# A change to a kernel

A Trainium2 kernel in raw Bass. Each change is traced through the code before it is run; then its result is given, and at the end why.

## The inputs

From the reference program:

~~~python
D_MODEL = 1024
BATCH = 1
SEQ = 512
DEPTH = 1
HEAD_DIM = 64
N_BRANCHES = 4
BRANCH_WIDTH = D_MODEL // 4
A_HEADS = BRANCH_WIDTH // HEAD_DIM
A_PATTERNS = ((128, 1), (512, 4), (2048, 16))
A_BLOCK = 128
B_HEADS = BRANCH_WIDTH // HEAD_DIM
B_LATENT = D_MODEL // 16
IDX_HEADS = 8
IDX_DIM = 32
TOPK_MAX = 256
TOPK_DIV = 4
Q_BLOCK = 128
C_HEADS = 4
C_KEY_DIM = 32
C_VAL_DIM = BRANCH_WIDTH // C_HEADS
C_GATE_RANK = 16
C_GATE_TAU = 16.0
C_CHUNK = 64
D_HEADS = 4
D_HEAD_SIZE = BRANCH_WIDTH // D_HEADS
D_DECAY_RANK = 16
D_ICLR_RANK = 16
D_GATE_RANK = 32
D_GN_EPS = 64e-5
D_IN_WIDTH = 3 * BRANCH_WIDTH + D_DECAY_RANK + D_ICLR_RANK + D_GATE_RANK
RPB_BUCKETS = 32
RPB_MAX_DIST = 2048
RPB_HEADS = A_HEADS + B_HEADS
MOE_GROUPS = 4
MOE_PER_GROUP = 8
MOE_EXPERTS = MOE_GROUPS * MOE_PER_GROUP
MOE_TOPK = 2
MOE_HIDDEN = 256
DN_ALPHA = (2 * DEPTH) ** 0.25
DN_BETA = (8 * DEPTH) ** -0.25
LN_EPS = 1e-5
IN_WIDTH = sum(w for _, w in IN_SPLITS)
DEPTH_2 = 2
GRID_W = 64
def setup_inputs(seed=0):
    out = dict(first_inputs(seed))
    for name, value in second_inputs(seed + 1).items():
        if name != "x":
            out[name + "_2"] = value
    return out
def setup_inputs(seed=0):
    import zlib
    import numpy as np
    out = dict(_drawn_inputs(seed))
    spreads = {}
    factors = {'b_kv_gain': 3.473,
     'c_norm_gain': 3.212,
     'd_w2': 3.517,
     'd_a0': 3.596,
     'd_k_k': 8.0,
     'd_k_a': 3.297,
     'd_gn_w': 4.162,
     'd_gn_b': 8.0,
     'router_g_bias': 6.278,
     'router_e_bias': 6.493,
     'norm_mem_g_2': 8.0,
     'ret_norm_g_2': 6.73,
     'pool_scale_2': 4.256,
     'na_q_norm_g_2': 8.0,
     'na_k_norm_g_2': 8.0,
     'na_rpb_2': 56.615,
     'mem_q_norm_g_2': 8.0,
     'mem_k_norm_g_2': 8.0,
     'norm_ffn_g_2': 2.965}
    for name, (base, spread) in spreads.items():
        noise = np.random.default_rng([zlib.crc32(name.encode()), seed]).standard_normal(out[name].shape)
        drawn = base * np.exp(spread * noise) if base else spread * noise
        out[name] = __import__('jax').numpy.asarray(drawn.astype(out[name].dtype))
    for name, factor in factors.items():
        out[name] = (out[name] * factor).astype(out[name].dtype)
    return out
~~~

## The kernel

This version passes the check below. Parts that the changes do not touch are left out, as marked.

~~~python
import math
from contextlib import ExitStack, contextmanager
import numpy as np
import concourse.bass as bass
from concourse import mybir
F32 = mybir.dt.float32
F32R = mybir.dt.float32r
ALU = mybir.AluOpType
ACT = mybir.ActivationFunctionType
AX = mybir.AxisListType
SEQ, D, FF, LAYERS, EXPERTS = 512, 1024, 2816, 2, 32
KT = D // 128
# ... lines 13 to 18 left out
STRIP = 896
# ... lines 20 to 38 left out
EARLY_GATES = (0, 3, 6, 9, 12)
EARLY = [u for u in range(4 * KT) if u % 16 in EARLY_GATES]
# ... lines 41 to 43 left out
CONST = {}
# ... lines 45 to 48 left out
KEPT = CONST["up_same"]
# ... lines 50 to 59 left out
NA_TABLE = 60
# ... lines 61 to 63 left out
        self.cleared_before, self.stages, self.together = ExitStack(), 0, None
class Order:
    def __init__(self, engine, sem):
        self.engine, self.sem, self.n = engine, sem, 0
# ... lines 68 to 71 left out
class Stream:
    def __init__(self, nc, ctx, dram):
# ... lines 74 to 79 left out
        self.split = ctx.enter_context(nc.semaphore("w_split"))
# ... lines 81 to 89 left out
        self.half = ctx.enter_context(nc.semaphore("w_half"))
# ... lines 91 to 97 left out
    def load(self, sp, upto=None):
# ... lines 99 to 123 left out
    def subtract(self, engine, upto=None):
# ... lines 125 to 160 left out
    with memory(k, w_hi=("r", SLOTS, CHUNK), w_lo=("r", SLOTS, CHUNK)) as (k.ws.hi, k.ws.lo):
# ... lines 162 to 164 left out
    with memory(k, xh=("r", KT, SEQ), xl=("r", KT, SEQ)) as (k.xh, k.xl):
        yield
class EarlyGates:
    def __init__(self, k, nc, ctx, first_chunk, tiles, banks, out):
        self.k, self.first, self.tiles, self.banks, self.out = k, first_chunk, tiles, banks, out
        self.loaded = [ctx.enter_context(nc.semaphore(f"gate_w_loaded{s}")) for s in range(2)]
        self.made = ctx.enter_context(nc.semaphore("gate_made"))
        self.copied = ctx.enter_context(nc.semaphore("gate_copied"))
        self.stored = [ctx.enter_context(nc.semaphore(f"gate_stored{s}")) for s in range(2)]
        self.rounded = ctx.enter_context(nc.semaphore("gate_rounded"))
        self.split = ctx.enter_context(nc.semaphore("gate_split"))
# ... lines 176 to 198 left out
    def fill(self, pe, n):
        for b in range(self.blocks, self.blocks + n):
            j, t = divmod(b, KT)
            if t == 0:
                pe.wait_ge(self.split, j + 1)
                if self.banks[j] in self.banks[:j]:
                    before = max(i for i in range(j) if self.banks[i] == self.banks[j])
                    pe.wait_ge(self.copied, before + 1)
            out, cols = self.k.bank[self.banks[j]][:, :], slice(128 * t, 128 * t + 128)
            hi, lo = self.hi[:, j % 2, cols], self.lo[:, j % 2, cols]
            pe.matmul(out, hi, self.k.xh[:, t, :], start=t == 0, stop=False)
            pe.matmul(out, hi, self.k.xl[:, t, :], start=False, stop=False)
            last = pe.matmul(out, lo, self.k.xh[:, t, :], start=False, stop=t == KT - 1)
            if t == KT - 1:
                last.then_inc(self.made, 1)
        self.blocks += n
    def copy(self, act, n, then_prepare=False):
        end = self.n_copied + n
        for j in range(self.n_copied, end):
            act.wait_ge(self.made, j + 1)
            if j >= 2:
                act.wait_ge(self.stored[j % 2], 16 * (j // 2))
            act.activation(self.rows[:, j % 2, :], self.k.bank[self.banks[j]][:, :], ACT.Copy).then_inc(self.copied, 1)
            self.n_copied = j + 1
            if then_prepare or j + 1 < end:
                self.prepare(act)
    def move(self, sp, n):
        for j in range(self.n_stored, self.n_stored + n):
            sp.wait_ge(self.copied, j + 1)
            sp.dma_start(self.out[j, :, :], self.rows[:, j % 2, :]).then_inc(self.stored[j % 2], 16)
            if j % 2 == 0 and j // 2 + 2 < self.tiles // 2:
                sp.wait_ge(self.split, j + 2)
                self.load(sp, j // 2 + 2)
        self.n_stored += n
# ... lines 233 to 243 left out
        with together(k, drained=drained), stage(k, *names) as out:
            yield out
        return
    block, held, sems = k.together
# ... lines 248 to 260 left out
def together(k, drained=False, met=False):
    nc = k.nc
    held, sems = ExitStack(), []
    with nc.Block(no_gpsimd_drain=not drained) as block:
        k.together = (block, held, sems)
        yield
        k.together = None
    k.cleared_before.close()
    clear(nc.sync, sems)
    if met:
        with nc.Block(no_gpsimd_drain=True):
            pass
        held.close()
    else:
        k.cleared_before = held
@contextmanager
def memory(k, **shapes):
    with ExitStack() as ctx:
        out = []
        for name, shape in shapes.items():
            dt = F32
            if shape[0] in ("r", "i"):
                dt, shape = (F32R if shape[0] == "r" else mybir.dt.int32), shape[1:]
            k.tensors += 1
            out.append(ctx.enter_context(k.nc.sbuf_tensor(f"{name}_{k.tensors}", [128, *shape], dt)))
        yield out[0] if len(out) == 1 else out
def const(k, name, rows=slice(0, 128)):
    if CONST[name] >= KEPT:
        return k.first_consts[rows, CONST[name] - KEPT:CONST[name] - KEPT + _widths[name]]
    return k.consts[rows, CONST[name]:CONST[name] + _widths[name]]
# ... lines 291 to 294 left out
        k.ws.load(sp, upto=1)
# ... lines 296 to 341 left out
def project(k, tiles, out, token_major, moving=None, n_moving=SEQ, first=None, aside=None, memory_aside=None,
            order=None, selection=None):
# ... lines 344 to 445 left out
    with memory(k, nrm=((13 if mean else 4), n)) as b:
        yield b[:, 0:2, :], b[:, 0:3, :], b[:, 3, :], b[:, 4, :] if mean else None, b[:, 5:13, :] if mean else None
def norm_programs(k, src, gain, bias, eps, mean, buffers, hi=None, lo=None, out=None, n=SEQ, loads=()):
# ... lines 449 to 455 left out
        for dst, from_dram in loads:
# ... lines 457 to 489 left out
    def vector(dve, summed, mean_ready, centred, squared, square_used, log_ready, rstd_ready, scaled,
               rounded, tile_done, order, loads_in):
        if mean:
# ... lines 493 to 495 left out
            for t in range(KT):
                dve.tensor_tensor(cent[:, t, :], src[:, t, :], mu, ALU.subtract).then_inc(centred, 1)
# ... lines 498 to 500 left out
        for i in range(KT + 1):
            if i < KT:
                if i >= 3:
                    dve.wait_ge(tile_done, i - 2)
                dve.tensor_tensor(y[:, i % 3, :], x[:, i, :], rstd, ALU.mult).then_inc(scaled, 1)
# ... lines 506 to 508 left out
            dve.wait_ge(scaled, t + 1)
            if out is not None:
                last = dve.tensor_scalar(out[:, t, :], y[:, t % 3, :], gain(t), bias(t), ALU.mult, ALU.add)
                if hi is not None:
                    last.then_inc(order, 1)
                    dve.wait_ge(order, t + 1)
# ... lines 515 to 541 left out
def merge(k, scale_residual, early, early_dram, tail):
    ws = k.ws
    late = [u for u in range(4 * KT) if u not in early]
    with memory(k, yh=("r", KT, SEQ), yl=("r", KT, SEQ), mh=("r", KT, SEQ), ml=("r", KT, SEQ), sig=(2, SEQ),
# ... lines 546 to 552 left out
        with stage(k, "gate_ready", "sigmoid_ready", "branch_ready", "banks_free", "branch_rounded", "merge_order",
# ... lines 554 to 568 left out
            def _(pe):
                for p in range(2):
                    pe.matmul(k.bank[4 + p][:, :], const(k, "blk64"), tail["y"][p], start=True, stop=True).then_inc(
# ... lines 572 to 599 left out
            def _(act):
# ... lines 601 to 618 left out
                for t in range(KT):
# ... lines 620 to 623 left out
                    act.activation(yh[:, t, :], k.yb[:, t, :], ACT.Copy).then_inc(rounded, 1)
# ... lines 625 to 658 left out
                    step(dve.tensor_tensor(y, y, tail["bonus"][p], ALU.add))
# ... lines 660 to 688 left out
def product_programs(k, tiles_in, hi, lo, scale_residual, banks, scaled=None):
    names = ("product_ready", "product_scaled", "product_added")
    ws = k.ws
    bank = [k.bank[b] for b in banks]
# ... lines 693 to 703 left out
    def vector(dve, dt, product_ready, product_scaled, product_added):
        dve.wait_ge(product_ready, dt + 1)
        if scaled is not None:
            if dt:
                dve.wait_ge(product_added, dt)
            dve.tensor_tensor(scaled, bank[dt % 2][:, :], k.rstd, ALU.mult).then_inc(product_scaled, 1)
            dve.wait_ge(product_scaled, dt + 1)
            dve.tensor_tensor(k.res[:, dt, :], k.res[:, dt, :], scaled, ALU.add).then_inc(product_added, 1)
# ... lines 712 to 715 left out
def root_programs(k, eps, sq, bank):
    names = ("squared", "square_used", "summed", "log_ready", "rstd_ready")
    def tensor(pe, squared, square_used, summed, log_ready, rstd_ready):
# ... lines 719 to 721 left out
        pe.matmul(bank[:, :], const(k, "ones"), sq[:, 1, :], start=False, stop=True).then_inc(summed, 1)
# ... lines 723 to 739 left out
def attention(k, units, outs, probt, strip_loads=(), gates=None, kept=None, shift=None, decays=None,
# ... lines 741 to 751 left out
    with memory(k, att_p=(6, SEQ), att_s=(6, 4)) as (prob, small), \
            stage(k, "scores_ready", "biased", "exp_ready", "probs_ready", "turned", "turned_copied", "unit_done",
                  "out_copied", "vector_order", *kept_names, *strip_names, *decay_names) as (
                block, scores_ready, biased, exp_ready, probs_ready, turned, turned_copied, unit_done, out_copied,
                order, *sems):
# ... lines 757 to 764 left out
        turn_bank = lambda i: k.bank[(first_score_bank + n_scores) % 8 + i % 2]
        out_bank = lambda p: k.bank[(first_score_bank + n_scores) % 8 + 2 + p % 2]
        @block.sync
        def _(sp):
            for s, (dst, src) in enumerate(strip_loads):
                if s >= 4:
                    sp.wait_ge(biased, last_of_strip[s - 4] + 1)
                sp.dma_start(dst, src).then_inc(strip_in[s % 4], 16)
# ... lines 773 to 777 left out
        def _(pe):
            if decays:
                decays["tensor"](pe, out_bank(1)).then_inc(gate_ready, 1)
            for s in range(steps + 3):
# ... lines 782 to 796 left out
                if 0 <= s - 2 < steps:
                    for v in (2 * s - 4, 2 * s - 3):
                        pe.wait_ge(probs_ready, v + 1)
                        if v >= 2:
                            pe.wait_ge(turned_copied, v - 1)
# ... lines 802 to 804 left out
                        last.then_inc(turned, 1)
                w = s - 3
                if w >= 0:
                    pe.wait_ge(turned_copied, 2 * w + 2)
# ... lines 809 to 822 left out
        def _(act):
# ... lines 824 to 832 left out
            for s in range(steps + 4):
# ... lines 834 to 852 left out
                if s < steps:
                    for i in (2 * s, 2 * s + 1):
                        u = units[i]
                        act.wait_ge(biased, i + 1)
                        if in_bank[i]:
                            act.wait_ge(turned, i - 5)
# ... lines 859 to 862 left out
                if 0 <= s - 2 < steps:
                    for v in (2 * s - 4, 2 * s - 3):
                        n = units[v]["n"]
                        act.wait_ge(turned, v + 1)
                        if s >= 4:
                            act.wait_ge(unit_done, s - 3)
                        act.activation(probt[:, v % 4, 0:n], turn_bank(v)[:, 0:n], ACT.Copy).then_inc(turned_copied, 1)
                w = s - 4
                if w >= 0 and w % 4 == 3:
                    act.wait_ge(unit_done, w + 1)
                    act.activation(outs[w // 4], out_bank(w // 4)[:, :], ACT.Copy).then_inc(out_copied, 1)
# ... lines 874 to 883 left out
        def _(dve):
# ... lines 885 to 887 left out
            for s in range(steps + 1):
# ... lines 889 to 907 left out
                if s < steps:
                    for i in (2 * s, 2 * s + 1):
# ... lines 910 to 916 left out
                        if i >= 6:
                            dve.wait_ge(turned, i - 5)
# ... lines 919 to 961 left out
def memory_rows(k, mem, scaled, gains, total):
# ... lines 963 to 975 left out
    def scalar(act, mem_in, mem_squared, mem_reduced, mem_summed, mem_log, mem_rstd_ready, mem_normed, mem_scaled0,
               mem_scaled1, mem_stored):
        act.wait_ge(mem_in, 16 * (1 + LAYERS))
        act.activation(scaled, mem, ACT.Square).then_inc(mem_squared, 1)
# ... lines 980 to 984 left out
        for t in range(KT):
            act.activation(scaled[:, t, :], mem[:, t, :], ACT.Copy, scale=gains[:, 0, t:t + 1]).then_inc(mem_scaled0, 1)
        act.wait_ge(mem_scaled0, KT)
        for t in range(KT):
            act.activation(mem[:, t, :], mem[:, t, :], ACT.Copy, scale=gains[:, 1, t:t + 1]).then_inc(mem_scaled1, 1)
    def tensor(pe, mem_in, mem_squared, mem_reduced, mem_summed, mem_log, mem_rstd_ready, mem_normed, mem_scaled0,
               mem_scaled1, mem_stored):
        pe.wait_ge(mem_reduced, 1)
        pe.matmul(k.bank[4][:, 0:256], const(k, "ones"), total, start=True, stop=True).then_inc(mem_summed, 1)
# ... lines 994 to 996 left out
    def vector(dve, mem_in, mem_squared, mem_reduced, mem_summed, mem_log, mem_rstd_ready, mem_normed, mem_scaled0,
               mem_scaled1, mem_stored):
        dve.wait_ge(mem_squared, 1)
        dve.tensor_reduce(total, scaled.rearrange("p t n -> p n t"), AX.X, ALU.add).then_inc(mem_reduced, 1)
# ... lines 1001 to 1006 left out
def first_selection(k, pj, work, ckv_work, top, select, kvt, gain):
# ... lines 1008 to 1012 left out
    tiles = [(score[:, i - 1, 0:128 * i + 128], top[:, i - 1, :], select[:, i - 1, 0:128 * i + 128]) for i in (1, 2, 3)]
# ... lines 1014 to 1037 left out
    def tensor(pe, j, product_copied, low_turned, low_copied, score_ready, rel_ready, rel_used, step_done, ckv_squared,
# ... lines 1039 to 1046 left out
        if j == SCORES + 2:
            pe.wait_ge(ckv_squared, 1)
            pe.matmul(k.bank[2][:, :], const(k, "blk64"), squares, start=True, stop=True).then_inc(ckv_summed, 1)
# ... lines 1050 to 1138 left out
        last = chunked(cum)[:, :, 63:64].to_broadcast([128, 8, 64])
# ... lines 1140 to 1152 left out
def mixers_ab(k, pj, av, bias_dram, select, kvt, decays):
    yb = k.yb
    kvt = kvt.rearrange("p (t n) -> p t n", n=128)
    with memory(k, strips=(4, STRIP), moved=(SEQ,)) as (strips, moved):
# ... lines 1157 to 1166 left out
        tiles = [slice(128 * t, 128 * t + 128) for t in range(4)]
# ... lines 1168 to 1188 left out
def mixers_cd(k, pj, av, cv, dec, qd, ki, ku, scratch):
# ... lines 1190 to 1192 left out
    R, K_, V = T1["dr"], T1["dk"], T1["dv"]
    gates = k.gates
# ... lines 1195 to 1197 left out
    ga = [k.first_consts[:, CONST[n] - KEPT:CONST[n] - KEPT + SEQ] for n in ("gla_mask", "reset64")]
    kk, at, bt = rs[0:2], rs[2:4], rs[4:6]
    bonus = [const(k, "reset128"), k.mats1[:, 0:SEQ]]
    tmp, tmp2 = wk[8], wk[9]
    bonus_terms = (bonus[0], tmp)
    rt, kt = pj[:, R:R + 2, :], pj[:, K_:K_ + 2, :]
# ... lines 1204 to 1206 left out
    tiles = [slice(128 * t, 128 * t + 128) for t in range(4)]
    vt = pj[:, 0:2, :].rearrange("p a (c n) -> p (a c) n", c=2)
    btt = pj[:, 2:4, :].rearrange("p a (c n) -> p (a c) n", c=2)
    ktt = pj[:, 4:6, :].rearrange("p a (c n) -> p (a c) n", c=2)
    turns = []
    for dst, src in ((vt, [pj[:, V + p, :] for p in range(2)]), (btt, bt), (ktt, [kt[:, 0, :], kt[:, 1, :]])):
# ... lines 1213 to 1221 stand in the diff
            grown = (up[:, 0, :], up[:, 1, :])
            shrunk = (cg[1], cw[1])
            shifted = (shift[:, :], lg[1])
            square_c = [att[:, p, :, :].rearrange("p a t -> p (a t)") for p in range(2)]
            rstd_c = [att[:, 2 + p, :, :].rearrange("p a t -> p (a t)") for p in range(2)]
            update_bank = lambda n: k.bank[1 + 2 * (n % 2) + n // 4][:, 256 * (n // 2 % 2):256 * (n // 2 % 2) + 256]
            att_bank = [k.bank[b] for b in (3, 4, 5, 0)]
            out_bank = [k.bank[b] for b in (5, 0)]
            low_rows = (slice(0, 16), slice(32, 48), slice(64, 96))
            with stage(k, "ku_turned", "ku_copied", "pair_ready", "pair_copied", "att_ready", "att_masked", "inner_ready",
# ... lines 1232 to 1247 stand in the diff
                @block.tensor
                def _(pe):
                    def attend(h):
                        rows = slice(32 * h, 32 * h + 32)
                        for t in range(4):
                            last = pe.matmul(att_bank[h][:, tiles[t]], ki[rows, tiles[t]], qd[rows, tiles[t]], start=True,
                                             stop=True)
                        last.then_inc(att_ready, 1)
                    def low_product(m, p, bank):
                        rows = low_rows[m]
                        pe.matmul(bank[:, :], k.mats1[rows, 128 * p:128 * p + 128], tl[rows, :], start=True,
                                  stop=True).then_inc(low_ready, 1)
                    def block_sum(bank, src):
                        return pe.matmul(bank[:, :], const(k, "blk64"), src, start=True, stop=True)
                    for t in range(4):
                        last = pe.transpose(k.bank[2][:, tiles[t]], ku[:, tiles[t]], const(k, "ident"))
# ... lines 1264 to 1281 left out
                    for p in range(2):
                        pe.wait_ge(d_squared, p + 1)
                        pe.wait_ge(att_masked, 3 + p)
                        block_sum(out_bank[p], nrm[p]).then_inc(d_summed, 1)
# ... lines 1286 to 1291 left out
                    gates.fill(pe, 4)
                    for h in range(4):
# ... lines 1294 to 1296 left out
                        for t in range(4):
                            pe.matmul(out_bank[h // 2][rows, tiles[t]], cv[:, t, 64 * h:64 * h + 64], att[:, h, t, :],
                                      start=t == 0, stop=False, skip_group_check=True)
                    gates.fill(pe, 12)
                    pe.wait_ge(states_ready, 1)
                    for p in range(2):
                        for n in range(8):
                            last = pe.matmul(out_bank[p][:, 64 * n:64 * n + 64], st[:, n, 128 * p:128 * p + 128],
# ... lines 1305 to 1331 stand in the diff
                    act.activation(tl[32:48, :], low[32:48, :], ACT.Copy).then_inc(inner_ready, 1)
                    act.activation(tl[64:96, :], low[64:96, :], ACT.Sigmoid).then_inc(inner_ready, 1)
                    gates.prepare(act)
                    for p in range(2):
                        act.wait_ge(kk_ready, p + 1)
                        act.activation(nrm[p], kk[p], ACT.Square).then_inc(d_squared, 1)
                    for p in range(2):
                        act.wait_ge(low_ready, 2 * p + 1)
                        act.activation(lg[p], k.bank[1 + 2 * p][:, :], ACT.Sigmoid, bias=p1("w0", p)).then_inc(
                            sigmoid_ready, 1)
                        act.wait_ge(low_ready, 2 * p + 2)
# ... lines 1343 to 1347 left out
                    gates.copy(act, 1, then_prepare=True)
# ... lines 1349 to 1353 left out
                    for p in range(2):
# ... lines 1355 to 1358 left out
                        act.activation(shifted[p], lg[p], ACT.Exp).then_inc(exps_ready, 1)
                        act.activation(zs[:, p, :], zs[:, p, :], ACT.Exp).then_inc(exps_ready, 1)
                    gates.copy(act, 1, then_prepare=True)
                    for p in range(2):
# ... lines 1363 to 1382 stand in the diff
                    heads = const(k, "gla_heads")
                    mask = const(k, "gla_mask").rearrange("p (a t) -> p a t", a=1).to_broadcast([128, 4, 128])
                    for p in range(2):
                        dve.tensor_scalar(kk[p], pj[:, K_ + p, :], p1("k_k", p), None, ALU.mult).then_inc(kk_ready, 1)
# ... lines 1387 to 1407 left out
                    for p in range(2):
                        c = tiled(cw[p])
                        step(dve.tensor_tensor(zs[:, p, :], c[:, :, 127], c[:, :, 63], ALU.subtract))
                        dve.tensor_tensor(zs[:, p, 0:3], zs[:, p, 0:3], c[:, 1:4, 63], ALU.add).then_inc(
# ... lines 1412 to 1434 left out
                    for p in range(2):
                        step(dve.tensor_tensor(bt[p], kk[p], ic[p], ALU.mult))
                    dve.wait_ge(terms_ready, 2)
                    for p in range(2):
                        dve.wait_ge(exps_ready, 4 * p + 4)
                        dve.tensor_tensor(bt[p], bt[p], grown[p], ALU.mult).then_inc(scaled, 1)
# ... lines 1441 to 1466 stand in the diff
    rows = [slice(64 * (h % 2), 64 * (h % 2) + 64) for h in range(4)]
    quarter = [slice(128 * h, 128 * h + 128) for h in range(4)]
    order_of_sets = []
    for n in range(2 * SETS + LAG):
# ... lines 1471 to 1474 left out
    on_vector = [n for n in range(SETS) if n != 8]
    on_scalar = (2, 3, 4, 6, 7, 8, 12, 14)
    before = lambda c, n: SETS * (c // 2) + n
    taken_before = lambda c, n: len(on_vector) * (c // 2) + sum(m < n for m in on_vector)
# ... lines 1479 to 1486 stand in the diff
            ed, el, md, nt, bi, ki, s1, s2 = (four(x) for x in tiles[8 * lane:8 * lane + 8])
            pq, pq2 = (own[:, 1 + 4 * lane + 2 * j:3 + 4 * lane + 2 * j, :].rearrange(
                "p a n -> p (a n)").rearrange("p (h t) -> p h t", h=4) for j in range(2))
            lanes.append(dict(ed=ed, el=el, md=md, nt=nt, bi=bi, ki=ki, s1=s1, s2=s2, s3=el, s4=md, s5=ed, pq=pq,
                              pq2=pq2, x=pq2[:, :, 0:128], q=pq2[:, :, 128:256], rr=rr_all[:, lane, :],
                              uu=uu_all[:, lane, :], bank=k.bank[4 * lane:4 * lane + 4]))
# ... lines 1493 to 1500 stand in the diff
        @block.tensor
        def _(pe):
            def by_head(out, left, right):
                for h in range(4):
                    last = pe.matmul(out[:, quarter[h]], left[:, h, :], right[:, h, :], start=True, stop=True)
                return last
            def by_head_wide(outs, left, right):
                for h in range(4):
# ... lines 1509 to 1517 stand in the diff
                if copied_before(c, n):
                    pe.wait_ge(copied[c % 2], copied_before(c, n))
                if n == 0:
                    for h in range(4):
                        p, r = h // 2, rows[h]
                        b = bank[h % 2]
                        pe.matmul(b[:, 256 * p:256 * p + 128], bt[p][r, cols], at[p][r, cols], start=True, stop=True)
                        last = pe.matmul(b[:, 256 * p + 128:256 * p + 256], at[p][r, cols], bt[p][r, cols],
                                         start=True, stop=True)
                elif n == 1:
                    for h in range(4):
                        p, r = h // 2, rows[h]
                        b = bank[2 + h % 2]
                        pe.matmul(b[:, 256 * p:256 * p + 128], kt[r, p, cols], at[p][r, cols], start=True, stop=True)
                        last = pe.matmul(b[:, 256 * p + 128:256 * p + 256], kt[r, p, cols], rt[r, p, cols],
# ... lines 1533 to 1570 left out
                elif n == 13:
# ... lines 1572 to 1574 left out
                else:
                    for h in range(4):
                        p, r = h // 2, rows[h]
                        us, vs = ln["uu"][:, 64 * h:64 * h + 64], vt[:, c, 64 * h:64 * h + 64]
                        if c < 3:
                            o = bank[2][r, 64 * p:64 * p + 64]
                            pe.matmul(o, btt[:, c, 64 * h:64 * h + 64], us, start=True, stop=False)
                            pe.matmul(o, ktt[:, c, 64 * h:64 * h + 64], vs, start=False, stop=True)
                        o = bank[h % 2][r, 128 * p:128 * p + 128]
                        if c:
                            pe.matmul(o, z[r, p, :], rt[r, p, cols], start=True, stop=False)
# ... lines 1586 to 1596 stand in the diff
                if n == 2:
                    act.activation(ln["s1"][:, :, :], four(bank[1][:, :]), ACT.Copy)
                    last = act.activation(ln["s2"][:, :, :], four(bank[2][:, :]), ACT.Copy)
                elif n == 3:
                    act.activation(ln["s3"][:, :, :], four(bank[0][:, :]), ACT.Copy)
                    last = act.activation(ln["s4"][:, :, :], four(bank[1][:, :]), ACT.Copy)
                elif n == 4:
                    last = act.activation(ln["s2"][:, :, :], four(bank[1][:, :]), ACT.Copy)
                elif n == 6:
                    last = act.activation(ln["s5"][:, :, :], four(bank[0][:, :]), ACT.Copy)
                elif n == 7:
                    last = act.activation(ln["s1"][:, :, :], four(bank[1][:, :]), ACT.Copy)
                elif n == 8:
                    last = act.activation(ln["s3"][:, :, :], four(bank[1][:, :]), ACT.Copy)
                elif n == 12:
# ... lines 1612 to 1618 left out
                last.then_inc(copied[c % 2], 1)
# ... lines 1620 to 1685 left out
def moe(k, gain1, bias1, gain2, bias2):
# ... lines 1687 to 1693 left out
    ident, ones, up, numbers = const(k, "ident"), const(k, "ones"), const(k, "up"), const(k, "count")
# ... lines 1695 to 1697 left out
    with memory(k, ring=(RING - RELOADED - 4, CHUNK), work=(13 * SEQ,), xt=(3, KT * 128), xtm=(4, D),
# ... lines 1699 to 1768 left out
        def memory_out(act, n):
            i, part = divmod(n, 2)
            act.wait_ge(mem_ready, n + 1)
            act.activation(mem_out[i][:, halves[part]], (keys_bank, values_bank)[part][i][:, :], ACT.Copy).then_inc(
# ... lines 1773 to 1820 left out
        def _(sp):
# ... lines 1822 to 1841 left out
            for i in range(LAYERS):
                for n, src in zip(mem_numbers[i], (k.mem_dram[i, :, :, :].rearrange("p t n -> p (t n)"),
# ... lines 1844 to 1846 left out
                    sp.dma_start(slots[n % RING], src).then_inc(mem_in[i], 16)
# ... lines 1848 to 1911 left out
        def _(pe):
# ... lines 1913 to 1968 left out
            def down(b):
                pe.wait_ge(turned_copied, b + 1)
# ... lines 1971 to 1983 left out
            def turn_hidden(b):
# ... lines 1985 to 1987 left out
                last.then_inc(turned, 1)
# ... lines 1989 to 2013 left out
            pe.wait_ge(turned_copied, PASSES)
# ... lines 2015 to 2042 left out
        def _(act):
            def rows_back(n):
                act.wait_ge(rows_turned, n + 1)
                act.activation(xtm[:, n // 2, halves[n % 2]], k.bank[2 + n % 2][:, :], ACT.Copy).then_inc(rows_out, 1)
            def rows_low(b):
# ... lines 2048 to 2050 left out
                act.activation(xt[:, b % 3, halves[0]], k.bank[2][:, :], ACT.Copy).then_inc(x_low, 1)
            def y_out_low(b):
# ... lines 2053 to 2055 left out
                act.activation(y_rows[b % 2][:, 0:SEQ], k.bank[4][:, :], ACT.Copy).then_inc(y_low, 1)
# ... lines 2057 to 2068 left out
            for u, c in enumerate(grid_order):
                act.wait_ge(grid_ready, len(grid_order) if u == 7 else u + 1)
                act.activation(grid_rows[u][0:n_grid, :], grid_bank[u][0:n_grid, :], ACT.Copy).then_inc(grid_copied, 1)
# ... lines 2072 to 2093 left out
            for q in range(4):
# ... lines 2095 to 2102 left out
                act.activation(shift, mean, ACT.Copy, scale=rstd).then_inc(rstd_done, 1)
                act.wait_ge(rstd_done, 4 * q + 3)
                act.activation(shift, shift, ACT.Copy, scale=-1.0).then_inc(rstd_done, 1)
# ... lines 2106 to 2113 left out
        def _(dve):
# ... lines 2115 to 2178 left out
            turns = spare[:, 0, 0:8 * most].rearrange("p (n b) -> p n b", b=most)
# ... lines 2180 to 2203 left out
            dve.tensor_tensor(held, held, spread8(const(k, "ids"), PASSES), ALU.mult).then_inc(places_ready, 1)
# ... lines 2205 to 2218 left out
            dve.tensor_scalar(weight_ids[:, :, :], weight_row[:, :, :], const(k, "ids")[:, 0:1], None, ALU.add).then_inc(
# ... lines 2220 to 2233 left out
            for b in range(PASSES):
# ... lines 2235 to 2240 left out
                dve.wait_ge(turned, b + 1)
                dve.tensor_copy(hid[b % 2], k.bank[6][:, 0:256]).then_inc(turned_copied, 1)
# ... lines 2243 to 2263 left out
def prepare(k, i, par, eps, pj, rv, nv, mk, mv, work, lgam, rcol, grid_loads, before):
# ... lines 2265 to 2273 left out
    at = 2 * SEQ + 2 * STRIP
    sq, r = k.yb[:, 0:2, :], k.yb[:, 2:4, :]
    cos, sin, turned = (k.yb[:, j, :] for j in (4, 5, 6))
# ... lines 2277 to 2282 left out
    with memory(k, region=(4 * n_pad,)) as region:
# ... lines 2284 to 2286 left out
        with stage(k, "mats_in", "mem_in", "tables_in", "strips_in", "share_in",
# ... lines 2288 to 2297 left out
            def _(sp):
# ... lines 2299 to 2304 left out
                sp.dma_start(work[:, 0:2 * STRIP], tables[:, 2 * SEQ:at]).then_inc(strips_in, 16)
# ... lines 2306 to 2370 left out
            def _(act):
# ... lines 2372 to 2378 left out
                for j in range(T2_TILES):
# ... lines 2380 to 2408 left out
                    if j == 7:
                        act.dma_start(share, tables[:, at:at + 2 * SEQ].rearrange("p (a n) -> p a n", n=SEQ)).then_inc(
# ... lines 2411 to 2416 left out
            def _(dve):
                step = Order(dve, order)
                g = k.par2[:, P2["decay"]:P2["decay"] + 8]
                def head(t):
                    src, gain = heads[t]
                    dve.wait_ge(head_rstd, t + 1)
                    dve.scalar_tensor_tensor(src, src, gain, r[:, t % 2, :], ALU.mult, ALU.mult).then_inc(head_done, 1)
# ... lines 2424 to 2428 left out
                def rotation(t):
# ... lines 2430 to 2434 left out
                    dve.tensor_tensor(turned, k.bank[4 + t % 2][:, :], sin, ALU.mult).then_inc(rotated_read, 1)
# ... lines 2436 to 2502 left out
    with memory(k, wsc=(2, 4, SEQ)) as wsc:
# ... lines 2504 to 2556 left out
def grid_bias_loads(bias, grid_dram, i):
    out = []
    for half in range(2):
        for h in range(4):
            src = bass.AP(tensor=grid_dram.tensor, offset=(NA_TABLE * i + 15 * h) * 4096, ap=[[64, 64], [4096, 15], [1, 64]])
            out.append((bias[64 * half:64 * half + 64, h, half:half + 15, :], src))
    return out
def mix(k, i, before, alone=None):
    par = lambda n, j=0: k.par2[:, P2[n] + j:P2[n] + j + 1]
    eps = k.eps[:, 1:2]
    with memory(k, pj2=(T2_TILES, SEQ), rv=(4, 256), nv=(4, 256), mk=(2, 256), mv=(2, 256)) as (
            pj, rv, nv, mk, mv):
        with memory(k, work=(2048,), lgam=(3, 8), rcol=(4,)) as (work, lgam, rcol):
            with memory(k, na_bias=(4, 16, 64)) as bias:
# ... lines 2571 to 2577 left out
                order = [(q, 2 * pair + half) for pair in range(2) for q in range(4) for half in range(2)]
# ... lines 2579 to 2597 left out
def layers(k, first_mixer_end):
# ... lines 2599 to 2602 left out
    with ExitStack() as joint:
        joint.enter_context(together(k, met=True))
        before = first_mixer_end()
        def meet():
            joint.pop_all().close()
            joint.enter_context(together(k, drained=True))
        with halves_of_activations(k), memory(k, layer_yb=(KT, SEQ)) as k.yb:
# ... lines 2610 to 2616 left out
def merge_and_feed_forward(k, mixed, gain, next_gain, eps, next_params, out):
# ... lines 2618 to 2621 left out
    with memory(k, ha=("r", nf, SEQ), hb=("r", nf, SEQ)) as (fh, fl):
# ... lines 2623 to 2646 left out
        with stage(k, "gate_ready", "gate_scaled", "sigmoid_ready", "branch_ready", "banks_free", "branch_rounded",
# ... lines 2648 to 2653 left out
                stored, order, *sems):
# ... lines 2655 to 2717 left out
            def _(act):
                act.wait_ge(mixed, 4)
                for t in range(KT):
                    act.activation(yh[:, t, :], k.yb[:, t, :], ACT.Copy).then_inc(branch_rounded, 1)
# ... lines 2722 to 2741 left out
                for j in range(nf):
# ... lines 2743 to 2746 left out
                    act.activation(fh[:, j, :], mid, ACT.Copy).then_inc(row_rounded, 1)
# ... lines 2748 to 2816 left out
    nothing = lambda *_: None
# ... lines 2818 to 2820 left out
def build(nc, dram):
    with ExitStack() as ctx:
        k = Kernel(nc, dram)
        ctx.callback(lambda: k.cleared_before.close())
        k.bank = [ctx.enter_context(nc.psum_tensor(f"bank{b}", [128, 512], F32)) for b in range(8)]
# ... lines 2826 to 2829 left out
        k.res, k.consts, k.par1, k.par2, k.mats1, k.mats2, k.eps = ctx.enter_context(memory(
# ... lines 2831 to 2834 left out
        k.picked_dram = nc.dram_tensor("picked_rows", (2 * SEQ, D), F32, kind="Internal").ap()
        k.grid_dram = nc.dram_tensor("grid_bias", (LAYERS * NA_TABLE, 4096), F32, kind="Internal").ap()
        k.mem_dram = nc.dram_tensor("memory_rows", (LAYERS, 128, KT, 256), F32, kind="Internal").ap()
        k.kv_dram = nc.dram_tensor("memory_keys", (LAYERS, 128, 2 * SEQ), F32, kind="Internal").ap()
# ... lines 2839 to 2845 stand in the diff
            with memory(k, pj=(T1_TILES, SEQ), av=(4, 256), cv=(4, 256), scratch=(6, SEQ)) as (pj, av, cv, scratch):
                with halves_of_weights(k), memory(k, rows=(2048,), tab=(8,), mem_gain=(LAYERS, KT), mem_total=(256,),
                                                  ckv_work=(2, SEQ), top=(3, 8)) as (
                        rows, tab, mem_gain, mem_total, ckv_work, top):
                    by_tile = lambda ap: ap.rearrange("p (t n) -> p t n", n=256)
                    project(k, T1_TILES, pj, [(av, 256), (cv, 256)], first=split_start(k),
# ... lines 2852 to 2854 left out
                            order=T1_ORDER,
# ... lines 2856 to 2859 left out
                with memory(k, gate_rows=(2, SEQ), gate_hi=("r", 2, CHUNK // 2), gate_lo=("r", 2, CHUNK // 2)) as (
# ... lines 2861 to 2871 left out
        with memory(k, before_halves=(RELOADED, CHUNK)) as k.before_halves:
# ... lines 2873 to 2897 left out
def weight_stream(v):
# ... lines 2899 to 2913 left out
    tiles = fm_blocks(fm).reshape(T1_TILES, KT, 128, 128)[T1_ORDER].reshape(-1, 128, 128)
# ... lines 2915 to 3070 left out
~~~

## The check

Each version is built for the chip and then run in the instruction-level simulator with its race detector on. The run must end, and the outputs must be finite and agree with the reference within bounds. A version can fail by a data race, a semaphore race, a deadlock, NaN or inf, wrong values, a read of memory that it has not written, or a refusal by the build. The simulator fills memory that was never written with NaN and refuses most reads of bytes that still belong to an earlier tile. The race detector takes semaphore waits and drains, with what follows from them, as order. Queue order serves between TensorE's matmuls and transposes, except in the row-tile case below; on another engine it does not order a compute instruction's write after an earlier compute instruction's read, whatever the distance. It also counts as data races, when nothing orders them, two engines on one PSUM bank and 32-partition quadrant, reads included; two matmuls from different row tiles of one tiling mode into one bank and quadrant; and two Pool instructions in which different Q7 cores both read or both write the same 16 partitions, the cores being counted from each operand's start partition. A wait on an engine's compute instruction covers its earlier compute instructions. Most reads of SBUF or PSUM bytes last written under another tensor's name are refused, padding included.

## Change 1, to the kernel above

~~~diff
--- before.py
+++ after.py
@@ -1213,9 +1213,7 @@
         for c in range(0, 4, 2):
             turns.append((dst[:, c:c + 2, :].rearrange("p c n -> p (c n)"),
                           [src[p][:, tiles[c + e]] for e in range(2) for p in range(2)]))
-    turn_bank = [k.bank[b] for b in (1, 2, 3, 4, 5, 0)]
-    turns_of_scalar = (0, 1, 4)
-    with memory(k, tl=(SEQ,), zs=(2, 4)) as (tl, zs):
+    with memory(k, tl=(SEQ,), zs=(2, 4)) as (tl, zs), together(k):
         with memory(k, kut=(4, 128), att=(4, 4, 128), st=(8, 256), up=(2, SEQ), shift=(SEQ,), norm0=(SEQ,)) as (
                 kut, att, st, up, shift, norm0):
             nrm = (norm0[:, :], cg[0])
@@ -1232,16 +1230,15 @@
                        "low_ready", "sigmoid_ready", "gate_copied", "update_ready", "states_ready", "out_ready",
                        "kk_ready", "d_squared", "d_summed", "bounded", "d_log", "norm_ready", "normed", "exponent_ready",
                        "exps_ready", "terms_ready", "bonus_summed", "bonus_done", "c_squared", "c_summed", "c_log",
-                       "c_rstd", "c_done", "scaled", "turned", "turned_by_vector", "turned_by_scalar",
-                       "vector_order") as (
+                       "c_rstd", "c_done", "scaled", "vector_order") as (
                     block, ku_turned, ku_copied, pair_ready, pair_copied, att_ready, att_masked, inner_ready,
                     low_ready, sigmoid_ready, gate_copied, update_ready, states_ready, out_ready,
                     kk_ready, d_squared, d_summed, bounded, d_log, norm_ready, normed, exponent_ready,
                     exps_ready, terms_ready, bonus_summed, bonus_done, c_squared, c_summed, c_log,
-                    c_rstd, c_done, scaled, turned, turned_by_vector, turned_by_scalar, order):
+                    c_rstd, c_done, scaled, order):
                 @block.sync
                 def _(sp):
-                    gates.move(sp, 5)
+                    gates.move(sp, 3)
                 @block.gpsimd
                 def _(pool):
                     gates.subtract(pool, 10)
@@ -1305,27 +1302,16 @@
                                              qd[:, 64 * n:64 * n + 64], start=False, stop=True, skip_group_check=True)
                         last.then_inc(out_ready, 1)
                     for p in range(2):
-                        low_product(2, p, k.bank[1 + p])
+                        pe.wait_ge(c_squared, p + 1)
+                        block_sum(k.bank[1 + p], square_c[p]).then_inc(c_summed, 1)
                     for p in range(2):
                         pe.wait_ge(terms_ready, p + 1)
                         block_sum(k.bank[3 + p], bonus_terms[p]).then_inc(bonus_summed, 1)
                     gates.fill(pe, 4)
                     for p in range(2):
-                        pe.wait_ge(gate_copied, p + 1)
-                        pe.wait_ge(c_squared, p + 1)
-                        block_sum(k.bank[1 + p], square_c[p]).then_inc(c_summed, 1)
-                    gates.fill(pe, 16)
-                    for i, (_, srcs) in enumerate(turns):
-                        if i < 2:
-                            pe.wait_ge(c_log, i + 1)
-                        elif i < 4:
-                            pe.wait_ge(bonus_done, i - 1)
-                            pe.wait_ge(scaled, 5)
-                        else:
-                            pe.wait_ge(c_done, i - 3)
-                        for j, src in enumerate(srcs):
-                            last = pe.transpose(turn_bank[i][:, tiles[j]], src, const(k, "ident"))
-                        last.then_inc(turned, 1)
+                        pe.wait_ge(c_log, p + 1)
+                        low_product(2, p, k.bank[1 + p])
+                    gates.fill(pe, 4)
                 @block.scalar
                 def _(act):
                     act.activation(tl[0:16, :], low[0:16, :], ACT.Tanh).then_inc(inner_ready, 1)
@@ -1363,20 +1349,15 @@
                         act.wait_ge(out_ready, p + 1)
                         act.activation(square_c[p], out_bank[p][:, :], ACT.Square).then_inc(c_squared, 1)
                     for p in range(2):
-                        act.wait_ge(low_ready, 5 + p)
-                        act.activation(ga[p], k.bank[1 + p][:, :], ACT.Copy).then_inc(gate_copied, 1)
-                    gates.copy(act, 1, then_prepare=True)
-                    for p in range(2):
                         act.wait_ge(c_summed, p + 1)
                         act.activation(rstd_c[p], k.bank[1 + p][:, :], ACT.Ln, scale=1.0 / 64,
                                        bias=k.eps[:, 1:2]).then_inc(c_log, 1)
                         act.wait_ge(c_log, p + 1)
                         act.activation(rstd_c[p], rstd_c[p], ACT.Exp, scale=-0.5).then_inc(c_rstd, 1)
-                    gates.copy(act, 2)
-                    act.wait_ge(scaled, 8)
-                    for i in turns_of_scalar:
-                        act.wait_ge(turned, i + 1)
-                        act.activation(turns[i][0], turn_bank[i][:, :], ACT.Copy).then_inc(turned_by_scalar, 1)
+                    for p in range(2):
+                        act.wait_ge(low_ready, 5 + p)
+                        act.activation(ga[p], k.bank[1 + p][:, :], ACT.Copy).then_inc(gate_copied, 1)
+                    gates.copy(act, 1, then_prepare=True)
                 @block.vector
                 def _(dve):
                     step = Order(dve, order)
@@ -1441,26 +1422,22 @@
                         dve.tensor_tensor(kt[:, p, :], kt[:, p, :], grown[p], ALU.mult).then_inc(scaled, 1)
                         dve.scalar_tensor_tensor(at[p], kk[p], -1.0, shifted[p], ALU.mult, ALU.mult).then_inc(scaled, 1)
                         dve.tensor_tensor(rt[:, p, :], rt[:, p, :], shrunk[p], ALU.mult).then_inc(scaled, 1)
-                    dve.wait_ge(low_ready, 6)
-                    for p in range(2):
-                        dve.wait_ge(bonus_summed, p + 1)
-                        dve.tensor_tensor(bonus[p], k.bank[3 + p][:, :], pj[:, V + p, :], ALU.mult).then_inc(bonus_done, 1)
+                    dve.wait_ge(bonus_summed, 1)
+                    dve.tensor_tensor(bonus[0], k.bank[3][:, :], pj[:, V, :], ALU.mult).then_inc(bonus_done, 1)
                     for p in range(2):
                         dve.wait_ge(c_rstd, p + 1)
                         step(dve.tensor_tensor(y_c[p], out_bank[p][:, :], rstd_c[p], ALU.mult))
                         dve.scalar_tensor_tensor(y_c[p], y_c[p], p1("c_norm", p), gate_c[p], ALU.mult, ALU.mult).then_inc(
                             c_done, 1)
-                    dve.wait_ge(scaled, 8)
-                    for i, (dst, _) in enumerate(turns):
-                        if i not in turns_of_scalar:
-                            dve.wait_ge(turned, i + 1)
-                            dve.tensor_copy(dst, turn_bank[i][:, :]).then_inc(turned_by_vector, 1)
+                    dve.wait_ge(low_ready, 6)
+                    dve.wait_ge(bonus_summed, 2)
+                    dve.tensor_tensor(bonus[1], k.bank[4][:, :], pj[:, V + 1, :], ALU.mult).then_inc(bonus_done, 1)
         pairs = lambda rows: [rows[:, t:t + 2, :].rearrange("p a n -> p (a n)") for t in (0, 2)]
         free = cg + [wk[8], wk[9], rs[0], rs[1], low, pj[:, V, :], pj[:, V + 1, :]] + pairs(av) + pairs(cv)
-        delta_chunks(k, at, bt, kt, rt, vt, btt, ktt, zs, free)
+        delta_chunks(k, at, bt, kt, rt, vt, btt, ktt, zs, free, turns, scaled, c_done, gate_copied, bonus_done)
     return dict(y=[k.yb[:, 6, :], k.yb[:, 7, :]], bonus=bonus, gate=ga, weight=lambda p: p1("gn_w", p),
                 bias=lambda p: p1("gn_b", p), eps=k.eps[:, 2:3])
-def delta_chunks(k, at, bt, kt, rt, vt, btt, ktt, zs, free):
+def delta_chunks(k, at, bt, kt, rt, vt, btt, ktt, zs, free, turns, scaled, c_done, gate_copied, bonus_done):
     SETS, LAG = 15, 3
     four = lambda ap: ap.rearrange("p (h t) -> p h t", h=4)
     wide = lambda name, n: const(k, name).rearrange("p (a t) -> p a t", a=1).to_broadcast([128, n, 128])
@@ -1479,8 +1456,9 @@
     copied_before = lambda c, n: len(on_scalar) * (c // 2) + sum(m < n for m in on_scalar)
     with memory(k, d_own=(9, SEQ), d_r=(2, 256), d_u=(2, 256), d_z=(2, 64)) as (own, rr_all, uu_all, z), \
             stage(k, "even_products", "odd_products", "even_taken", "odd_taken", "even_copied", "odd_copied",
-                  "vector_order") as (
-                block, even_products, odd_products, even_taken, odd_taken, even_copied, odd_copied, order):
+                  "turned", "turned_copied", "vector_order") as (
+                block, even_products, odd_products, even_taken, odd_taken, even_copied, odd_copied, turned, turned_copied,
+                order):
         tiles = free + [own[:, 0, :]]
         lanes = []
         for lane in range(2):
@@ -1493,8 +1471,12 @@
         @block.sync
         def _(sp):
             k.ws.to_load = k.ws.n_loaded + SLOTS
+            sp.wait_ge(k.gates.split, 10)
             k.ws.load(sp)
+            k.gates.move(sp, 2)
             k.gates.end(sp)
+        gates = k.gates
+        turn_bank = [k.bank[b] for b in (4, 5, 7, 4, 5, 7)]
         products_done = (even_products, odd_products)
         taken = (even_taken, odd_taken)
         copied = (even_copied, odd_copied)
@@ -1509,9 +1491,23 @@
                     last = pe.matmul(outs[h // 2][:, 256 * (h % 2):256 * (h % 2) + 256], left[:, h, :],
                                      right[:, h, :], start=True, stop=True)
                 return last
+            def turn_tiles(i):
+                if i >= 3:
+                    pe.wait_ge(turned_copied, i - 2)
+                for j, src in enumerate(turns[i][1]):
+                    last = pe.transpose(turn_bank[i][:, quarter[j]], src, const(k, "ident"))
+                last.then_inc(turned, 1)
+            pe.wait_ge(scaled, 8)
+            pe.wait_ge(c_done, 2)
+            pe.wait_ge(gate_copied, 2)
             for c, n in order_of_sets:
                 ln = lanes[c % 2]
                 bank, cols = ln["bank"], quarter[c]
+                if (c, n) == (1, 0):
+                    pe.wait_ge(bonus_done, 2)
+                    pe.wait_ge(turned_copied, 6)
+                elif (c, n) == (1, 1):
+                    pe.wait_ge(gates.copied, 9)
                 ready = {1: 0, 2: 1}.get(n, n)
                 if taken_before(c, ready):
                     pe.wait_ge(taken[c % 2], taken_before(c, ready))
@@ -1586,11 +1582,34 @@
                         pe.matmul(o, us, ln["bi"][:, h, :], start=not c, stop=False)
                         last = pe.matmul(o, vs, ln["ki"][:, h, :], start=False, stop=True)
                 last.then_inc(products_done[c % 2], 1)
+                if (c, n) == (0, 1):
+                    pe.wait_ge(bonus_done, 2)
+                    for i in range(3):
+                        turn_tiles(i)
+                    gates.fill(pe, 2)
+                elif (c, n) == (0, 2):
+                    for i in range(3, 6):
+                        turn_tiles(i)
+                    gates.fill(pe, 2)
+                elif (c, n) in ((3, 11), (3, 12), (3, 13)):
+                    gates.fill(pe, {11: 2, 12: 3, 13: 3}[n])
         @block.scalar
         def _(act):
+            def copy_turned(i):
+                act.wait_ge(turned, i + 1)
+                act.activation(turns[i][0], turn_bank[i][:, :], ACT.Copy).then_inc(turned_copied, 1)
+            act.wait_ge(scaled, 8)
+            for i in range(3):
+                copy_turned(i)
             for c, n in order_of_sets:
                 if n not in on_scalar:
                     continue
+                if (c, n) == (0, 3):
+                    for i in range(3, 6):
+                        copy_turned(i)
+                    gates.copy(act, 1)
+                elif (c, n) == (3, 14):
+                    gates.copy(act, 1)
                 ln = lanes[c % 2]
                 bank = ln["bank"]
                 act.wait_ge(products_done[c % 2], before(c, n) + 1)
@@ -2839,7 +2858,7 @@
         gate_sems = ExitStack()
         gate_dram = nc.dram_tensor("early_gates", (len(EARLY), 128, SEQ), F32, kind="Internal").ap()
         k.gates = EarlyGates(k, nc, gate_sems, PROJECT_CHUNKS, len(EARLY),
-                             [7 if j < 5 else 6 + j % 2 for j in range(len(EARLY))], gate_dram)
+                             [7, 7, 7, 7, 7, 7, 6, 7, 6, 3], gate_dram)
         k.ws.limit = PROJECT_CHUNKS
         k.rstd = k.mats1[:, 0:SEQ]
         with halves_of_activations(k), memory(k, yb=(KT, SEQ), first_consts=(CONSTS - KEPT,)) as (k.yb, k.first_consts):
~~~

### Trace

1. Hunks in order.
 - h1: drops the old `turn_bank` (1,2,3,4,5,0) and `turns_of_scalar`; wraps the stage and `delta_chunks` in `together(k)`.
 - h2: drops three turn semaphores; the sync engine moves 3 gate tiles, not 5.
 - h3 (tensor): c_summed sums go first into banks 1, 2; gate low products follow `c_log`; `fill` 16 becomes 4; turns leave.
 - h4 (scalar): rstd before the `ga` copies; one gate copy remains last; turn copies leave.
 - h5 (vector): `bonus[0]` first, `bonus[1]` last; turn copies leave; new arguments to `delta_chunks`.
 - h6–h8: `turned`, `turned_copied` in the delta stage; sync waits `split` 10, then moves 2; `turn_bank` = 4,5,7,4,5,7.
 - h9–h11: tensor start waits, `turn_tiles`, fills after (0,1), (0,2), (3,11..13); scalar turn copies and two gate copies.
 - h12: gate banks `[7, 7, 7, 7, 7, 7, 6, 7, 6, 3]`.

2. Fill count. KT = 8 and `EARLY` has 10 tiles, so 80 blocks. The first stage loses 16 and gains 4, which is 12 fewer. Delta adds 2+2+2+3+3 = 12, so the total is kept. With 80 as the old end, the first stage now ends at 68: tile 7 (blocks 56–63) ends with the first trailing `fill(pe, 4)`, and the last one does blocks 64–67 of tile 8 in bank 6. Delta finishes tile 8 at block 71 after (0,2), and tile 9 at block 79 after (3,13).

3. Does splitting `copy(act, 2)` into two single copies lose the preparation of tile 9? The old call prepared once between its copies and the new ones do not. `prepare` is left out, but `move` gives a bound: for j = 4 it does `sp.wait_ge(self.split, j + 2)`, that is split 6. The old first stage moved tiles 5–9, so j = 4 was moved earlier and six tiles were already prepared by then. The explicit `gates.prepare(act)` is then tile 6, and the copies of tiles 5, 6 and 7 prepare 7, 8 and 9. Ten tiles are prepared, so `split` 10 can be reached.

4. Row slots. Copy of tile 8 needs `stored[0]` at 64 (tiles 0, 2, 4, 6) and tile 9 needs `stored[1]` at 64 (1, 3, 5, 7). `gates.move(sp, 3)` stores 5, 6, 7, so both values arrive.

5. First stage, banks 1 and 2. The Ln read raises `c_log`; the tensor engine waits `c_log` p+1 before `low_product(2, p, ...)` writes the same bank; the scalar engine waits `low_ready` 5+p before `ga`. No cycle: sums, Ln, product, copy.

6. `bonus[0]` is also `bonus_terms[0]`. It is overwritten after `bonus_summed` 1, which the matmul reading it raises. `bonus[1]` lies on `mats1`, read by the low products; `low_ready` 6 precedes its write.

7. Lane 0 banks. (0,0) writes 0 and 1, (0,1) writes 2 and 3. Bank 0 readers end with `c_done` 2, banks 1 and 2 with `gate_copied` 2. Bank 3's reader is the first bonus, earlier on the vector engine than `c_done`, so it is covered too.

8. Lane tiles. If `cg` has four tiles (16 needed, 12 listed besides), lane 0 takes `cg`, `wk[8]`, `wk[9]`, `rs[0]`, `rs[1]`, not the V rows the turns read. Lane 1 holds those, and (1,0) waits `turned_copied` 6.

9. Turns, bank by bank. i = 0 writes bank 4: its bonus read is closed by `pe.wait_ge(bonus_done, 2)`. i = 1 writes bank 5 = `out_bank[0]`: closed by `c_done` 2. i = 3, 4, 5 wait `turned_copied` 1, 2, 3.

10. i = 2 writes bank 7. What read bank 7 last? Tile 7 has `banks[7]` = 7. Its copy is the first stage's last `gates.copy(act, 1, then_prepare=True)`, an ACTIVATE reading `k.bank[7]` and raising `copied` to 8. Does the tensor engine wait for `copied` 8 before the transposes?

11. Its waits up to there:
 - Tile 8's start waits `copied` 7 (`before` = 6, bank 6) and `split` 9. By step 3, tile 8 is prepared after the copy of tile 6, so `split` 9 does not follow from the copy of tile 7.
 - `scaled` 8 and `c_done` 2 are vector increments; they rest on `c_rstd`, which the scalar engine raises before that copy.
 - `gate_copied` 2 comes from the two `ga` ACTIVATEs directly before the gate copy; a wait on them covers earlier instructions, not the next.
 - At (0,0) and (0,1), `taken_before(0, 0)` and `copied_before` are 0, so neither waits.
 - `bonus_done` 2 rests on `low_ready`, `bonus_summed` and `c_rstd`.
 - `turn_tiles(0..2)` has no wait, since i < 3.
 None covers `copied` 8.

12. Could the stage boundary order them? Both stages now sit in one `together(k)`, whose printed body opens one Block and yields once. The lines by which `stage` joins it are left out, but nothing printed inserts a barrier, and explicit start waits are what delta uses. The first explicit wait for the gate copies is `gates.copied` 9 at (1,1), too late for i = 2.

13. So transposes write all four quadrants of bank 7 while the scalar read of tile 7 may still run. The Trainium skill's page "PSUM — Partial Sum Buffer" says a TensorE write and a ScalarE read in one bank and quadrant at once raise an error, so software must order them. Separately, an overwritten tile 7 would spoil a gate row.

14. Remaining places. Bank 6: tile 8 is copied before the scalar's (0,3), and (1,1) waits `copied` 9. Bank 3 for tile 9: chunk 2's sets precede if lane 1 trails as `LAG` suggests; the order lines are left out. Deadlock: scalar copies 0–2 need only products through (0,1), and `made` 9 comes after (0,2), ahead of what the copy before (0,3) needs. No cycle appears.

15. Weighing. Counts, slots and the other banks close. The open place is turn 2 in bank 7 against the copy of gate tile 7: no printed wait orders them, and the detector goes by waits, not by timing. The forecast is a data race on PSUM bank 7; the doubt is the unprinted `prepare` and `stage`.

Verdict before the run: it fails with a data race (chance of passing: 17 in 100).

### Result

The version failed with a data race.

~~~text
PsumBankConflict: PSUM bank conflict (core 0): PE WRITE(bank7) and the earlier Activation READ(bank7) both use PSUM bank 7, partitions 0-31, and nothing orders them: the earlier instruction is Activation instruction #196 and engine PE is only synchronized with Activation instructions through #195.
Prior Instruction I-2820 : ACT Activation wait:S[gate_stored1]>=48 out=[dt.float32@gate_rows_24_set+512:[[1024, 128], [1, 512]]] in=[dt.float32@bank7_set:[[512, 128], [1, 512]], 0, 1, 0] func=ActivationFunctionType.Copy  update:S[gate_copied]++1
Current Instruction I-2995 :  PE Matmult out=[dt.float32@bank7_set:[[512, 128], [1, 128]]] in=[dt.float32@consts_2_set:[[936, 128], [1, 128]], dt.float32@scratch_15_set+2048:[[3072, 128], [1, 128]]] start_tensor_calc=True stop_tensor_calc=True is_transpose=True tile_size=(128, 128) tile_position=(0, 0) 
~~~

## Trying a fix

Steps 10 to 13 found this fault. Activation #196 (I-2820) is gate tile 7's copy, its wait on gate_stored1 being 16 * (7 // 2) = 48. PE I-2995 is turn 2's first transpose, ordered only through #195. Turn 2 needs gates.copied 8.

~~~diff
--- before.py
+++ after.py
@@ -1495,4 +1495,6 @@
                 if i >= 3:
                     pe.wait_ge(turned_copied, i - 2)
+                elif i == 2:
+                    pe.wait_ge(gates.copied, 8)
                 for j, src in enumerate(turns[i][1]):
                     last = pe.transpose(turn_bank[i][:, quarter[j]], src, const(k, "ident"))
~~~

The eighth increment of gates.copied comes from the copy of tile 7, so the new wait orders that read of bank 7 before turn 2. The copy stands ahead of every turn copy on the scalar engine and needs only made 8 and stored[1] at 48, so no cycle appears. Turn 5 follows through turned_copied 3, and lane 1 through gates.copied 9. Left-out preparation and set-order lines, and memory shared by the two joined stages, carry the remaining risk. Chance of passing: 84 in 100.

The patched version passed the check.

The patched version passed, so the added wait on `gates.copied` 8 closes the reported pair; it was not run on a chip. It cures the fault: the eighth increment is that of the conflicting read, and turns 0 and 1 need not wait for it. It gives up only the overlap of that copy with turn 2 and with the tensor engine's work behind turn 2, and it keeps the whole change. The forecast's remaining doubts rested on left-out lines. The printed code shows no other unordered pair that needs mending.

## Why change 1 failed

The deciding rule, from the check's text and the Trainium skill's page "PSUM — Partial Sum Buffer", is that two engines on one bank and quadrant need an order. Before the change the turn banks were 1, 2, 3, 4, 5, 0, so no turn touched bank 7. A chip can be harmed: on overlap the page gives a collision error and wrong reads, and a late copy would store transposed data (not run).

The trace in hindsight. The forecast was right, with the right pair: steps 10 and 11 decided it. Two details are false. Step 1 numbers the hunks up to h12, but the diff has ten: what it calls h6–h8 are hunks 6 and 7, h9–h11 are hunks 8 and 9, and h12 is hunk 10; nothing later rests on the numbers. Step 11 says of "`scaled` 8 and `c_done` 2" that "they rest on `c_rstd`"; only `c_done` does, since the `scaled` increments stand before the vector engine's first `c_rstd` wait. The conclusion holds, as neither covers `copied` 8. Step 12 rested on left-out `stage` lines; the message settles that nothing there orders the pair. Steps 3, 8 and 14 rested partly on left-out lines (`prepare`, the size of `cg`, the set order); the patched version's pass agrees with their conclusions in the simulator. Recounted, the 68 and 80 blocks agree.

To carry over. When work moves to a PSUM bank that another helper also uses, find that bank's last reader and check that a wait covers that very instruction: a semaphore raised by the instruction just before it on the same engine does not.
